# Two-layer transformer block with gating, differential attention and a recurrent scan

A Trainium2 kernel in Tile, and a series of changes to it. Each change is traced through the code, then its result is given.

Each of the two layers normalizes and modulates the tokens, projects them in column blocks on the Tensor engine, runs a gating branch, a recurrent scan branch and differential attention, and applies the output projection. The operands of the projections and of the scores are split into high and low float32r parts, and three products are accumulated in PSUM. In `attention` a software pipeline over (head, token tile) units computes scores for unit `i`, combines the two softmaxes of unit `i-1`, transposes unit `i-2` through `pt` tiles into `PT`, and multiplies unit `i-3` by `v`. Weights, `vh`, `pc` and `PT` share the eight slots of tag `W`, and intermediates pass between phases through DRAM tiles. The framework derives the semaphores from tile accesses, while `ch` adds issue-order edges within the Tensor, Vector and Scalar engines.

## The inputs

The reference program's inputs, by name, type and shape:

~~~text
x: float32 [1, 1024, 1024]
c: float32 [1, 1024]
ctx: float32 [1, 256, 1024]
c_ctx: float32 [1024]
w_ada: float32 [2, 1024, 3072]
b_ada: float32 [2, 3072]
norm_w: float32 [2, 1024]
w_in: float32 [2, 1024, 3856]
w_out: float32 [2, 1024, 1024]
a_ln_w: float32 [2, 256]
a_ws: float32 [2, 4, 128, 128]
a_bs: float32 [2, 4, 128]
b_lam: float32 [2, 4, 64]
b_subln_w: float32 [2, 128]
c_conv_w: float32 [2, 5, 768]
c_a_log: float32 [2, 2, 4]
c_dt_bias: float32 [2, 2, 4]
c_norm_w: float32 [2, 64]
final_norm_w: float32 [1024]
~~~

## The kernel

This version passes the check below. Parts that the changes do not touch are left out, as marked.

~~~python
import math
import numpy as np
import concourse.bass as bass
import concourse.tile as tile
from concourse import mybir
F32 = mybir.dt.float32
F32R = mybir.dt.float32r
AF = mybir.ActivationFunctionType
ALU = mybir.AluOpType
AX = mybir.AxisListType
PSUM = bass.MemoryType.PSUM
DRAM = bass.MemoryType.DRAM
P = 128
DM = 1024
KC = 8
NCTX = 256
NTOK = 1280
NT = 10
EPS = 1e-6
LAYERS = 2
NAW = 14
CU, CV, CZ = 0, 256, 512
BQ, BK, BV, BZ = 768, 1280, 1792, 2304
GQ, GK, GV, GZ = 2816, 3072, 3328, 3584
def shape_constants():
# ... lines 26 to 41 left out
    cos = np.tile(np.cos(ang).astype(np.float32), (4, 1))
    sin = np.tile((np.sin(ang) * sign[:, None]).astype(np.float32), (4, 1))
    return {"masks": np.ascontiguousarray(masks), "cossin": np.ascontiguousarray(np.stack([cos, sin], axis=1))}
def build(tc, A, out, dbg=None, stop=None):
    nc = tc.nc
    V, S, G, T = nc.vector, nc.scalar, nc.gpsimd, nc.tensor
    from contextlib import ExitStack
    es = ExitStack()
    const = es.enter_context(tc.tile_pool(name="const", bufs=1))
    big = es.enter_context(tc.tile_pool(name="big", bufs=1))
    dram = es.enter_context(tc.tile_pool(name="dram", bufs=1, space=DRAM))
    def dma(o, i):
        nc.sync.dma_start(out=o, in_=i)
    def dmar(o, i):
        nc.gpsimd.dma_start(out=o, in_=i)
    def dr(name, shape, dt=F32):
        return dram.tile(shape, dt, name=name)
    def slot(shape, dt=F32, name="s"):
        return big.tile(shape, dt, tag="S", bufs=8, name=name, padded_shape=None)
    def wslot(shape, dt=F32, name="w"):
        return big.tile(shape, dt, tag="W", bufs=8, name=name)
    def t2(shape, dt=F32, name="t2"):
        return big.tile(shape, dt, tag="T2", bufs=5, name=name)
    def sm(shape, name="sm"):
        return big.tile(shape, F32, tag="sm", bufs=14, name=name)
    def smg(shape, name="smg"):
        return big.tile(shape, F32, tag="smg", bufs=8, name=name)
    def bc(ap, n, axis):
        shp = list(ap.shape)
        shp.insert(axis, n)
        return ap.unsqueeze(axis).to_broadcast(shp)
    ident = const.tile([P, 128], F32, name="ident")
    dma(ident, A["masks"][:, 0:128])
    mhalf = const.tile([P, 17], F32, name="mhalf")
    G.memset(mhalf[:, 0:16], -0.5)
    G.memset(mhalf[:, 16:17], -1.0)
    def pair(t, st, key, load=None):
        if t % 2 == 0:
            st[key] = t2([P, 2, 256], name=key)
            if load is not None:
                dma(st[key], load[t:t + 2].rearrange("t p c -> p t c"))
        return st[key][:, t % 2]
    def put(t, st, key, dst):
        if t % 2:
            dma(dst[t - 1:t + 1].rearrange("t p c -> p t c"), st[key])
    def rsq(o, i):
        n = i.shape[-1]
        G.tensor_tensor(out=o, in0=i, in1=mhalf[:, 0:n], op=ALU.pow)
    def affine(o, i, a, b):
        V.tensor_scalar(out=o, in0=i, scalar1=float(a), scalar2=float(b), op0=ALU.mult, op1=ALU.add)
    cact = const.tile([P, KC, 2], F32, name="cact")
    cf = const.tile([P, 16], F32, name="cf")
    ones = const.tile([P, 1], F32, name="ones")
    G.memset(ones, 1.0)
    W = Ws = [None, None]
    def cond_consts(ps):
        rows = t2([16, 128], name="crow")
        dma(rows[0:8], A["c"].rearrange("o (k p) -> (o k) p", p=P))
        dma(rows[8:16], A["c_ctx"].rearrange("(k p) -> k p", p=P))
        pt = ps.tile([P, 512], F32, tag="g", name="ptc0")
        T.transpose(pt[:, 0:16], rows, ident[0:16, 0:16])
        th = cf
        S.activation(out=th, in_=pt[:, 0:16], func=AF.Tanh, scale=0.5)
        V.scalar_tensor_tensor(out=th, in0=th, scalar=1.0, in1=pt[:, 0:16], op0=ALU.add, op1=ALU.mult)
        V.tensor_scalar(out=th, in0=th, scalar1=0.5, scalar2=None, op0=ALU.mult)
        V.tensor_copy(cact.rearrange("p k w -> p w k"), th.rearrange("p (w k) -> p w k", w=2))
    def layer_consts(l, ps):
        W = {}
# ... lines 110 to 114 left out
        pt = ps.tile([P, 512], F32, tag="g", name="ptrow")
        T.transpose(pt[:, 0:66], rows, ident[0:66, 0:66])
        cols = const.tile([P, 66], F32, name=f"cols{l}")
# ... lines 118 to 121 left out
        W["sc"] = const.tile([P, KC, 2], F32, name=f"sc{l}")
        W["sh"] = const.tile([P, KC, 2], F32, name=f"sh{l}")
        W["gate"] = dr(f"gate{l}", [2, DM])
        W["bs"] = const.tile([P, 4], F32, name=f"bs{l}")
        V.tensor_scalar(out=W["bs"], in0=cols[:, 62:66], scalar1=0.5, scalar2=None, op0=ALU.mult)
        return W
    def layer_consts2(l, W, ps, gp):
        lw = gp.tile([P, 256], F32, tag="lnw", bufs=1, name=f"lnw{l}")
        dma(lw, A["a_ln_w"][l].partition_broadcast(P))
        W["lnw"] = lw
        sw = gp.tile([P, 128], F32, tag="subw", bufs=1, name=f"subw{l}")
# ... lines 133 to 137 left out
        cw = gp.tile([P, 64], F32, tag="cnw", bufs=1, name=f"cnw{l}")
# ... lines 139 to 141 left out
        dtb = gp.tile([P, 8], F32, tag="dtb", bufs=1, name=f"dtb{l}")
        dma(dtb, A["c_dt_bias"][l].rearrange("d h -> (d h)").partition_broadcast(P))
        W["dtb"] = dtb
        al = gp.tile([P, 8], F32, tag="alog", bufs=1, name=f"alog{l}")
# ... lines 146 to 157 left out
        nl = const.tile([P, 1], F32, tag="nlam", name=f"nlam{l}")
# ... lines 159 to 161 left out
    def layer_ws(l, W, ps, gp):
        ws = t2([P, 4, 128], name="wsraw")
        dma(ws, A["a_ws"][l].rearrange("g i j -> i g j"))
        pt = ps.tile([P, 512], F32, tag="g", name="ptws")
        for g in range(4):
            T.transpose(pt[:, g * 128:(g + 1) * 128], ws[:, g, :], ident)
        W["wsT"] = gp.tile([P, 4, 128], F32, tag="wsT", bufs=1, name=f"wsT{l}")
        S.activation(out=W["wsT"].rearrange("p g i -> p (g i)"), in_=pt, func=AF.Copy, scale=0.5)
    def ada_gen(l, ps, alloc, parts, depth):
        steps = [(part, k) for part in parts for k in range(KC)]
        raws = []
        def load():
            if len(raws) < len(steps):
                part, k = steps[len(raws)]
                raw = alloc(F32, "aw")
                dma(raw, A["w_ada"][l][k * 128:(k + 1) * 128, part * 1024:(part + 1) * 1024])
                raws.append(raw)
# ... lines 179 to 182 left out
        for i, (part, k) in enumerate(steps):
            if k == 0:
                pr = ps.tile([P, 512], F32, tag="g", name="pada")
# ... lines 186 to 189 left out
            if k == KC - 1:
                a = alloc(F32, "arow", [2, 1024])
                if part < 2 and pt is None:
                    pt = ps.tile([P, 512], F32, tag="g", name="padT")
# ... lines 194 to 209 left out
    def ada_mod(W, pt):
        pv = pt[:, 0:32].rearrange("p (c w) -> p c w", w=2)
        bA = W["bada"]
        V.tensor_tensor(out=W["sh"], in0=pv[:, 0:8, :], in1=bc(bA[:, 0:8], 2, 2), op=ALU.add)
        V.tensor_tensor(out=W["sc"], in0=pv[:, 8:16, :], in1=bc(bA[:, 8:16], 2, 2), op=ALU.add)
        V.scalar_tensor_tensor(out=W["sc"], in0=W["sc"], scalar=1.0, in1=bc(W["nw"], 2, 2), op0=ALU.add, op1=ALU.mult)
    def gate_slow(l, ps):
# ... lines 217 to 219 left out
        def load():
            if len(raws) < len(steps):
                h, k = steps[len(raws)]
                raw = t2([P, 512], name="aw2")
                dma(raw, A["w_ada"][l][k * 128:(k + 1) * 128, 2048 + h * 512:2560 + h * 512])
                raws.append(raw)
        load()
        yield
        for n, (h, k) in enumerate(steps):
# ... lines 229 to 238 left out
            if k == KC - 1:
                for w, a in zip(ws, acc):
                    p = ps.tile([P, 512], F32, tag="g", name="pgs")
# ... lines 242 to 261 left out
    def h_group(hT, W, g, xn, ps):
        which = 1 if g == 0 else 0
        for kk in range(4):
            pt = ps.tile([P, 2, 256], F32, tag="g", name="pth")
# ... lines 266 to 270 left out
            for k2 in range(2):
# ... lines 272 to 280 left out
                E = V if k2 else G
                E.tensor_tensor(out=hT[k][:, 1, g * 256:(g + 1) * 256], in0=h32[:, k2, :], in1=hi.bitcast(F32),
                                op=ALU.subtract)
    def wblock(wd, c0, n, perm=False, alloc=wslot, eng=None):
        his, los = [], []
        for hf in range(2):
            raw = alloc([P, 4, n], name="wraw")
            dma(raw, wd[hf * 512:(hf + 1) * 512, c0:c0 + n].rearrange("(k p) c -> p k c", p=P))
            hi = wslot([P, 4, n], F32R, name="whi")
            lo = wslot([P, 4, n], F32R, name="wlo")
            if perm:
                src = raw.rearrange("p k (c s a x) -> p a (k c) s x", s=2, a=2, x=32)
                hv = hi.rearrange("p k (c a s x) -> p a (k c) s x", s=2, a=2, x=32)
                lv = lo.rearrange("p k (c a s x) -> p a (k c) s x", s=2, a=2, x=32)
                for a in range(2):
                    S.copy(hv[:, a], src[:, a])
                    (V if hf else G).tensor_tensor(out=lv[:, a], in0=src[:, a], in1=hv[:, a].bitcast(F32), op=ALU.subtract)
            else:
                S.copy(hi, raw)
                (eng or (G, V)[hf]).tensor_tensor(out=lo, in0=raw, in1=hi.bitcast(F32), op=ALU.subtract)
            his.append(hi)
            los.append(lo)
        return his, los
    def wk(ws, k):
        return ws[k // 4][:, k % 4]
    def col_block(hT, blk, groups, consume, psm, tick=None):
        his, los = blk
        for ct in range(2):
            for t0, n in groups:
                ps = psm.tile([P, 512], F32, tag="mm", name="pscol")
# ... lines 311 to 318 left out
    def tok_block(hT, blk, tiles, n, consume, psm, c0=0, tick=None):
        his, los = blk
        todo = []
        for t in tiles:
            a, b = c0(t) if callable(c0) else (0, n)
            ps = psm.tile([P, 512], F32, tag="mm", name="pstok")
            i = 0
            for wsrc, hl in ((his, 0), (his, 1), (los, 0)):
                for k in range(KC):
                    T.matmul(ps[:, a:b], hT[k][:, hl, t * 128:(t + 1) * 128], wk(wsrc, k)[:, a:b],
                             start=(i == 0), stop=(i == 23))
                    i += 1
            todo.append(consume(t, ps))
            if len(todo) > 2 and todo[-3]:
                todo[-3]()
            if tick:
                tick(1)
        for f in todo[-2:]:
            if f:
                f()
    def gz_setup(l, W, gx):
        tiles = list(range(2, NT)) if l == LAYERS - 1 else list(range(NT))
        gt = gx.tile([P, NT, 16], F32, tag="gates", bufs=1, name="gates")
        def zc_consume(t, ps):
            V.tensor_copy(gt[:, t, :], ps[:, 256:272])
            if t in tiles:
                th = t2([P, 256], name="zth")
                S.activation(out=th, in_=ps[:, 0:256], func=AF.Tanh, scale=0.5)
                V.scalar_tensor_tensor(out=th, in0=th, scalar=1.0, in1=ps[:, 0:256], op0=ALU.add, op1=ALU.mult)
                zv = th.rearrange("p (h d) -> p h d", h=4)
                G.tensor_tensor(out=zv, in0=zv, in1=bc(W["cnw"], 4, 1), op=ALU.mult)
                dma(D[l]["zC"][t], th)
        def run(hT, blk, ts, psm):
            tok_block(hT, blk, ts, 272, zc_consume, psm, c0=lambda t: (0, 272) if t in tiles else (256, 272))
        return gt, run
    def layer(l, W, hT, ps_m, gp, ps_g, D, blk, gt, hook):
# ... lines 355 to 362 left out
        gx, gp = gp, gs.enter_context(tc.tile_pool(name=f"gg{l}", bufs=1, side="right"))
        g2 = ExitStack()
        gk = g2.enter_context(tc.tile_pool(name=f"gk{l}", bufs=1, side="right"))
        masks = gk.tile([P, 384], F32, tag="masks", bufs=1, name="masks")
        dma(masks, A["masks"][:, 128:512])
        cossin = gx.tile([P, 2, 64], F32, tag="cossin", bufs=1, name="cossin")
# ... lines 369 to 371 left out
        mraw = gk.tile([P, 512], F32, tag="g2", bufs=G2, name="mraw")
        dma(mraw[:, 0:384], A["masks"][:, 512:896])
        mr = gk.tile([P, 384], F32R, tag="mr", bufs=1, name="mr")
# ... lines 375 to 377 left out
        beta = gp.tile([P, 2, NT, 4], F32, tag="beta", bufs=1, name="beta")
# ... lines 379 to 382 left out
        nd = gp.tile([P, 3, 32, 32], F32, tag="nd", bufs=1, name="nd")
        nc1 = gp.tile([P, 8, 32], F32, tag="nc1", bufs=1, name="nc1")
        n12 = gp.tile([P, NT, 4, 32], F32, tag="n12", bufs=1, name="n12")
        G.memset(nd[:, 2, 16:32, :], 0.0)
        half = gp.tile([P, 2], F32, tag="half", bufs=1, name="half")
        V.tensor_reduce(out=half, in_=ident.rearrange("p (c b x) -> p b c x", c=2, b=2), axis=AX.XY, op=ALU.add)
        def sml(name):
            return gk.tile([P, NT, 8], F32, tag="g1", bufs=G1, name=name)
# ... lines 391 to 412 left out
        ghr = gk.tile([P, NT, 8], F32R, tag="g8h", bufs=1, name="g8h")
        S.copy(ghr, g8)
        gh = ghr.bitcast(F32)
        gl = gk.tile([P, NT, 8], F32, tag="g8l", bufs=1, name="g8l")
        V.tensor_tensor(out=gl, in0=g8, in1=gh, op=ALU.subtract)
        pe = ps_g.tile([P, 512], F32, tag="g", name="pcum")
# ... lines 419 to 421 left out
        EG = gp.tile([P, 4, NT, 4], F32, tag="EG", bufs=1, name="EG")
        S.activation(out=EG.rearrange("p a t h -> p (a t h)"), in_=pe[:, 0:160], func=AF.Exp)
        EGL = gp.tile([P, 2, NT, 4], F32, tag="EGL", bufs=1, name="EGL")
        LX = 1288
        NJ = 1284
        conv_state = {}
        def conv_finish(ci, X):
            acc = gk.tile([P, NJ], F32, tag="g5", bufs=3, name="cacc")
# ... lines 430 to 436 left out
            for t0, nt, j0 in ((0, 2, 0), (2, 4, 260), (6, 4, 260 + 512))[lo // 260:]:
                pt = ps_g.tile([P, 4, 128], F32, tag="g", name="ptc")
                for i in range(nt):
                    T.transpose(pt[:, i, :], acc[:, j0 + i * 128:j0 + (i + 1) * 128], ident)
                o = gk.tile([P, 4, 128], F32, tag="g2", bufs=G2, name="cout")
# ... lines 442 to 456 left out
        def conv_consume(base):
            def f(ct, t0, n, ps):
                if t0 in (0, 256):
                    X = gk.tile([P, LX], F32, tag="g5", bufs=3, name="convx")
# ... lines 461 to 467 left out
                else:
                    X = conv_state["X"]
# ... lines 470 to 480 left out
        def prep0(t):
            qk = gk.tile([P, 512], F32, tag="g2", bufs=G2, name="qk")
            e0 = 0 if t in tiles else 4
            dma(qk[:, e0 * 64:], D["gk"][t, :, e0 * 64:512])
            return qk, e0
        def prep1(t, qk, e0):
            pt = ps_g.tile([P, 512], F32, tag="g", name="ptqk")
# ... lines 488 to 491 left out
            qkT = gk.tile([P, 512], F32, tag="g2", bufs=G2, name="qkT")
            S.copy(qkT[:, e0 * 64:], pt[:, e0 * 64:])
            Es = []
            for d, (mk, tri, lastc) in enumerate(dirs):
                gms = []
                for eng, gv in ((G, gh), (V, gl)):
                    gm = gk.tile([P, 4, 64], F32R, tag="g1", bufs=G1, name="gm")
                    eng.tensor_tensor(out=gm, in0=bc(tri, 4, 1), in1=bc(gv[:, t, d * 4:d * 4 + 4], 64, 2), op=ALU.mult)
                    gms.append(gm.rearrange("p h i -> p (h i)"))
                pd = ps_g.tile([P, 512], F32, tag="g", name="pd")
# ... lines 502 to 504 left out
                E = gk.tile([P, 512], F32, tag="g2", bufs=G2, name="E")
# ... lines 506 to 509 left out
        def prep2(t, qkT, Es):
            pk = ps_g.tile([P, 2, 256], F32, tag="g", name="pkq")
# ... lines 512 to 518 left out
            for d, (mk, tri, lastc) in enumerate(dirs):
                E = Es[d]
                Nt = gk.tile([P, 256], F32, tag="g1", bufs=G1, name="Nt")
# ... lines 522 to 534 left out
                AQ = gk.tile([P, 2, 256], F32, tag="g2", bufs=G2, name="AQ")
# ... lines 536 to 540 left out
        def solve():
            pf = ExitStack()
            gf = pf.enter_context(tc.tile_pool(name=f"gf{l}", bufs=1, side="right"))
            F = gf.tile([P, 3, 32, 32], F32, name="F")
# ... lines 545 to 547 left out
            bt = gf.tile([P, 4, 32], F32, name="bt")
            bp = gf.tile([P, 2, 32], F32, name="bp")
# ... lines 550 to 563 left out
            for k in range(31, 0, -1):
                n = 32 - k
                tv = gf.tile([P, 3, 256], F32, tag="tmp", bufs=2, name="stmp")[:, :, 0:k * n].rearrange("p s (r c) -> p s r c", r=k)
# ... lines 567 to 576 left out
        def pre(d, t, u):
# ... lines 578 to 581 left out
            WY = u["WY"] = gp.tile([P, 2, 4, 64], F32, tag="wy", bufs=4, name="WY")
# ... lines 583 to 586 left out
            QT = gp.tile([P, 128], F32, tag="qt", bufs=3, name="QT")
            kv = gp.tile([P, 2, 4, 64], F32, tag="g2", bufs=7, name="kv")
# ... lines 589 to 592 left out
            if t in tiles:
                AQ = u["AQ"] = gp.tile([P, 2, 256], F32, tag="g2", bufs=7, name="AQr")
                dma(AQ.rearrange("p c x -> p (c x)"), D["AQ"][d, t])
            yield
            pl = ps_g.tile([P, 512], F32, tag="g", name="pl2")
# ... lines 598 to 607 left out
            pl2 = ps_g.tile([P, 512], F32, tag="g", name="pl3")
# ... lines 609 to 619 left out
            ke = gp.tile([P, 4, 64], F32, tag="g1", bufs=G1, name="ke")
# ... lines 621 to 623 left out
            pw = ps_g.tile([P, 512], F32, tag="g", name="pw")
# ... lines 625 to 631 left out
        def scan(ts, us):
# ... lines 633 to 639 left out
            for d in halves:
                if second[d]:
                    o2[d] = gp.tile([P, 256], F32, tag="g1", bufs=G1, name="otb")
                    dma(o2[d], D["oF"][ts[d]])
                    zt[d] = gp.tile([P, 256], F32, tag="g1", bufs=G1, name="zt")
                    dma(zt[d], D["zC"][ts[d]])
            ot = [gp.tile([P, 256], F32, tag="fin", bufs=2, name="ot") for d in halves] if live else None
            def each(ps, lhs, rhs):
                for h in range(4):
                    for d in halves:
                        T.matmul(ps[R[d], h * 64:h * 64 + 64], lhs(d, h), rhs(d)[:, h * 64:h * 64 + 64], start=True, stop=True)
            for n in range(2):
                R, O = (side(n), side(1 - n)), (side(1 - n), side(n))
                VS, Sd = [None, None], [None, None]
                for d in halves:
                    if "VS" not in prevs[d]:
                        VS[d] = gp.tile([P, 256], F32, tag=f"vs{d}", bufs=2, name="VS")
# ... lines 657 to 660 left out
                    Sd[d] = gp.tile([P, 4, 64], F32, tag="sd", bufs=2, name="Sd")
                    G.tensor_tensor(out=Sd[d][R[d]], in0=VS[d][O[d]].rearrange("p (h x) -> p h x", h=4),
                                    in1=bc(EGL[O[d], d, ts[d], :], 64, 2), op=ALU.mult)
                ch = (n, 1 - n)
                pA = ps_g.tile([P, 512], F32, tag="g", name="pA")
                each(pA, lambda d, h: us[d]["WY"][:, ch[d], h, :], lambda d: VS[d])
                for d in halves:
                    S.copy(VS[d][R[d]], pA[R[d], 0:256])
                yield
                pS = ps_g.tile([P, 512], F32, tag="g", name="pS")
                each(pS, lambda d, h: us[d]["kt"][R[d], h, :], lambda d: VS[d][R[d]])
                for d in halves:
                    VN = gp.tile([P, 256], F32, tag=f"vs{d}", bufs=2, name="VS")
                    V.tensor_tensor(out=VN[R[d]], in0=Sd[d][R[d]].rearrange("p h x -> p (h x)"), in1=pS[R[d], 0:256], op=ALU.add)
                    prevs[d]["VS"] = VN
                if live:
                    po = ps_g.tile([P, 512], F32, tag="g", name="po")
                    each(po, lambda d, h: us[d]["AQ"][:, ch[d], h * 64:h * 64 + 64], lambda d: VS[d])
                    for d in halves:
                        S.copy(ot[d][R[d]], po[R[d], 0:256])
                yield
            if not live:
# ... lines 683 to 699 left out
        def run(*gens):
            for g in gens:
                if g is not None:
                    next(g, None)
        qks = [prep0(0), prep0(1)]
        ps1 = prep1(0, *qks[0])
        for t in range(NT):
            if t + 2 < NT:
                qks.append(prep0(t + 2))
            nxt = prep1(t + 1, *qks[t + 1]) if t + 1 < NT else None
            prep2(t, *ps1)
            ps1 = nxt
        g2.close()
        gm = gs.enter_context(tc.tile_pool(name=f"gm{l}", bufs=1, side="right"))
        M = gm.tile([P, 3, 32, 32], F32, name="M")
        solve()
        gp = gs.enter_context(tc.tile_pool(name=f"gn{l}", bufs=1, side="right"))
# ... lines 717 to 738 left out
        def av_consume(t, ps):
# ... lines 740 to 746 left out
            if t % 2 == 0:
                av["vn"] = t2([P, 512], name="vn")
            vn = av["vn"]
            V.tensor_scalar(out=vn[:, t % 2 * 256:t % 2 * 256 + 256], in0=ps[:, 0:256], scalar1=mv[:, 0:1], scalar2=rs,
                            op0=ALU.subtract, op1=ALU.mult)
            def later():
                p2 = ps_m.tile([P, 512], F32, tag="mm", name="psA")
                vg = vn.rearrange("p (t g d) -> p t g d", t=2, g=4)
                for g in range(4):
                    T.matmul(p2[:, g * 128:(g + 1) * 128].rearrange("p (t d) -> p t d", t=2), W["wsT"][:, g, :], vg[:, :, g, :],
                             start=True, stop=True)
                V.tensor_tensor(out=vg, in0=p2.rearrange("p (g t d) -> p t g d", t=2, g=4),
                                in1=bc(W["lnw"].rearrange("p (g d) -> p g d", g=4), 2, 1), op=ALU.mult)
                for tt in range(2):
                    G.tensor_tensor(out=vg[:, tt], in0=vg[:, tt], in1=bc(W["bs"], 64, 2), op=ALU.add)
                dma(D["sA"][t - 1:t + 1].rearrange("t p c -> p t c"), vn.rearrange("p (t c) -> p t c", t=2))
            return later if t % 2 else None
        def au_consume(t, ps):
            u = pair(t, av, "us", D["sA"])
            V.tensor_tensor(out=u, in0=u, in1=ps[:, 0:256], op=ALU.mult)
            put(t, av, "us", D["uA"])
        def az_consume(t, ps):
            th = pair(t, av, "zta")
            S.activation(out=th, in_=ps[:, 0:256], func=AF.Tanh, scale=0.5)
            V.scalar_tensor_tensor(out=th, in0=th, scalar=1.0, in1=ps[:, 0:256], op0=ALU.add, op1=ALU.mult)
            pair(t, av, "usz", D["uA"])
            if t % 2:
                G.tensor_tensor(out=av["zta"], in0=av["zta"], in1=av["usz"], op=ALU.mult)
            put(t, av, "zta", D["y"][:, :, 0:256])
        def rope_consume(base, dst, qscale):
            def f(ct, t0, n, ps):
                r = t2([P, 512], name="rr")
                la = max(0, NCTX - t0)
                if la:
                    S.copy(r[:, 0:la], ps[:, 0:la])
                m = n - la
                lt0 = t0 + la - NCTX
                xs = t2([P, 512], name="xs")
                V.stream_shuffle(xs[:, 0:m], ps[:, la:n], [(i + 16) % 32 for i in range(32)])
                nr = m // 64
                for a in range(2):
                    pr = slice(a * 64, a * 64 + 64)
                    for (eng, w, dst_, src) in ((V, 0, r[pr, la:n], ps[pr, la:n]), (G, 1, xs[pr, 0:m], xs[pr, 0:m])):
                        if a == 0:
# ... lines 791 to 798 left out
                V.scalar_tensor_tensor(out=r[:, 0:n], in0=r[:, 0:n], scalar=qscale, in1=xs[:, 0:n],
                                       op0=ALU.mult, op1=ALU.subtract)
                for hl, src in ((0, xs), (1, r)):
                    dma(dst[base + ct, hl, :, t0:t0 + n], src[:, 0:n])
            return f
        def bv_consume(off):
            def f(t, ps):
                S.copy(pair(t, av, "vt"), ps[:, 0:256])
                put(t, av, "vt", D["vB"][:, :, off:off + 256])
            return f
        def bz_consume(off):
            def f(t, ps):
                th = pair(t, av, "ztb")
                S.activation(out=th, in_=ps[:, 0:256], func=AF.Tanh, scale=0.5)
                V.scalar_tensor_tensor(out=th, in0=th, scalar=1.0, in1=ps[:, 0:256], op0=ALU.add, op1=ALU.mult)
                if t % 2:
                    zv = av["ztb"].rearrange("p t (h d) -> p (t h) d", h=2)
                    G.tensor_tensor(out=zv, in0=zv, in1=bc(W["subw"], 4, 1), op=ALU.mult)
                put(t, av, "ztb", D["zB"][:, :, off:off + 256])
            return f
# ... lines 819 to 821 left out
        for c0, f in ((CV, av_consume), (CU, au_consume), (CZ, az_consume)):
            tok_block(hT, wblock(wd, c0, 256), tiles, 256, f, ps_m)
        spec = []
        for hb in range(2):
            spec += [(BV, hb, tiles0, False), (BZ, hb, tiles, False), (BK, hb, groups, True), (BQ, hb, groups_q, True)]
        blks = [wblock(wd, spec[0][0], 256)]
        tick = None
        for i, (c0, hb, ts, perm) in enumerate(spec):
            if i + 1 < len(spec):
                c1, h1, _, p1 = spec[i + 1]
                blks.append(wblock(wd, c1 + h1 * 256, 256, perm=p1))
            if i == (3 if l == 0 else 4):
                tick, head0 = hook()
            if i == 4:
                head0()
            if perm:
                f = rope_consume(2 * hb, D["k"] if c0 == BK else D["q"], 1.0 if c0 == BK else -0.125)
                col_block(hT, blks[i], ts, f, ps_m, tick)
            else:
                tok_block(hT, blks[i], ts, 256, (bv_consume if c0 == BV else bz_consume)(hb * 256), ps_m, tick=tick)
        if tick:
            tick(100)
    def load_head(l, D, heads, h, alloc=slot):
        q0 = NCTX if l == LAYERS - 1 else 0
        q = alloc([P, 2, NTOK], F32R, name="qst")
        k = alloc([P, 2, NTOK], F32R, name="kst")
        for s in range(2):
            for a in range(2):
                o, i = slice(s * 64 + a * 32, s * 64 + a * 32 + 32), slice(a * 64 + s * 32, a * 64 + s * 32 + 32)
                dmar(k[o], D["k"][h, :, i].rearrange("w p n -> p w n"))
                dmar(q[o, :, q0:], D["q"][h, :, i, q0:].rearrange("w p n -> p w n"))
        v = wslot([P, NT, 128], name="vh")
        dma(v, D["vB"][:, :, h * 128:(h + 1) * 128].rearrange("t p c -> p t c"))
        heads[h] = (q, k, v)
    def attention(l, W, D, psc, ps1, heads, switch, wstep, zp):
        last = l == LAYERS - 1
        tiles = list(range(2, NT)) if last else [2, 3, 0, 4, 5, 1, 6, 7, 8, 9]
        def load_z(u):
            z = u["z"] = zp.tile([P, 128], F32, tag="zt", bufs=3, name="zt")
            dma(z, D["zB"][u["t"], :, u["h"] * 128:(u["h"] + 1) * 128])
        last_on = {}
        def ch(i):
            p = last_on.get(i.ins.engine)
            if p is not None:
                tc.add_manual_dep(i.ins, p.name, mybir.DependencyInfo(
                    mybir.DependencyClass.NoSync, mybir.DependencyReason.DATA), reason="order")
            last_on[i.ins.engine] = i.ins
        def score(u):
            h, t = u["h"], u["t"]
            q, k, v = heads[h]
            nk = u["nk"] = NCTX if t < 2 else NTOK
            st = u["st"] = big.tile([P, 12], F32, tag="ast", bufs=8, name="ast")
            ex = u["ex"] = slot([P, 2, NTOK], name="ex")
            sc = psc.tile([P, 2, 1536], F32, tag="sc", bufs=1, name="sc")
            for k0 in range(0, nk, 512):
                n = min(512, nk - k0)
                for i, (a, b) in enumerate(((0, 0), (0, 1), (1, 0))):
                    for s in range(2):
                        r = slice(s * 64, s * 64 + 64)
                        ch(T.matmul(sc[:, s, k0:k0 + n], q[r, a, t * 128:(t + 1) * 128], k[r, b, k0:k0 + n],
                                    start=(i == 0), stop=(i == 2)))
            for s in range(2):
                ch(V.tensor_scalar(out=ex[:, s, 0:nk], in0=sc[:, s, 0:nk], scalar1=1.0, scalar2=None, op0=ALU.mult,
                                   op1=ALU.min, accum_out=st[:, 2 + s:3 + s]))
        def expo(u):
            nk, st, ex = u["nk"], u["st"], u["ex"]
            for s in range(2):
                ch(S.activation(out=ex[:, s, 0:nk], in_=ex[:, s, 0:nk], func=AF.Exp, scale=-1.0, bias=st[:, 2 + s:3 + s],
                                accum_out=st[:, s:s + 1]))
        def combine(u):
            nk, st, ex = u["nk"], u["st"], u["ex"]
            ch(V.reciprocal(st[:, 4:5], st[:, 1:2]))
            ch(V.tensor_scalar(out=st[:, 5:6], in0=st[:, 0:1], scalar1=W["nlam"], scalar2=st[:, 4:5], op0=ALU.mult, op1=ALU.mult))
            pc = u["pc"] = wslot([P, NTOK], name="pc")
            ch(V.scalar_tensor_tensor(out=pc[:, 0:nk], in0=ex[:, 1, 0:nk], scalar=st[:, 5:6], in1=ex[:, 0, 0:nk],
                                      op0=ALU.mult, op1=ALU.add))
            G.tensor_tensor(out=st[:, 7:8], in0=st[:, 0:1], in1=st[:, 0:1], op=ALU.mult)
        def flip(u, j):
            nkt, pc = u["nk"] // 128, u["pc"]
            if j == 0:
                u["PT"] = wslot([P, NT, 128], name="PT")
            k0 = (0, 4, 6)[j]
            n = min(nkt, (4, 6, 10)[j]) - k0
            if n <= 0 and j != 1:
                return
            u["bank"] = pt = ps1.tile([P, 4, 128], F32, tag="pt", bufs=2, name="ptp")
            for i in range(n):
                ch(T.transpose(pt[:, i, :], pc[:, (k0 + i) * 128:(k0 + i + 1) * 128], ident))
            if n > 0:
                ch(S.copy(u["PT"][:, k0:k0 + n], pt[:, 0:n]))
        def pv(u, bank):
            h, t, nk, PT = u["h"], u["t"], u["nk"], u["PT"]
            v = heads[h][2]
            nkt = nk // 128
            u["o"] = o = bank[:, 2, :]
            for i in range(nkt):
                ch(T.matmul(o, PT[:, i, :], v[:, i, :], start=(i == 0), stop=(i == nkt - 1)))
        def finish(u):
            h, t, st, z, o = u["h"], u["t"], u["st"], u["z"], u["o"]
            y0 = t2([P, 128], name="y0")
            ch(S.copy(y0, o))
            y = t2([P, 128], name="yb")
            ch(S.activation(out=y, in_=y0, func=AF.Square, accum_out=st[:, 6:7]))
            G.tensor_scalar(out=st[:, 7:8], in0=st[:, 7:8], scalar1=128 * EPS, scalar2=st[:, 6:7], op0=ALU.mult, op1=ALU.add)
            rsq(st[:, 8:9], st[:, 7:8])
            G.tensor_tensor(out=y0, in0=y0, in1=z, op=ALU.mult)
            G.tensor_tensor(out=y, in0=y0, in1=st[:, 8:9].to_broadcast([P, 128]), op=ALU.mult)
            dma(D["y"][t, :, 256 + h * 128:256 + (h + 1) * 128], y)
        units = [{"h": h, "t": t} for h in range(4) for t in tiles]
        n = len(units)
        at = lambda i: units[i] if 0 <= i < n else None
        i0 = len(tiles) + 2
        for i in range(n + 2 + 1):
            u, f, w, c = at(i), at(i - 2), at(i - 2 - 1), at(i - 1)
            if u:
                score(u)
            if f:
                load_z(f)
                flip(f, 0)
                flip(f, 1)
            if u:
                expo(u)
            if c:
                combine(c)
            if w:
                pv(w, f["bank"] if f else ps1.tile([P, 4, 128], F32, tag="pt", bufs=2, name="ptp"))
            if f:
                flip(f, 2)
            if w:
                finish(w)
            if u:
                if u["t"] == (4 if l == 0 else 3) and u["h"] < 3:
                    load_head(l, D, heads, u["h"] + 1)
            if i == i0:
                switch()
            for j in range(16):
                if i == i0 + 1 + j * (n - i0 - 2) // 16:
                    wstep(j)
    def load_wout(l, gp, wt, raws, step):
        half = lambda n: slice(n % 2 * 512, n % 2 * 512 + 512)
        if step + 1 < 2 * KC:
            n = step + 1
            raws.append(t2([P, 512], name="wor"))
            dmar(raws[n], A["w_out"][l][n // 2 * 128:(n // 2 + 1) * 128, half(n)])
        if step < 0:
            return
        if step % 2 == 0:
            wt.append(gp.tile([P, 2, DM], F32R, tag="wo", bufs=KC, name="wo"))
        w, cs = wt[step // 2], half(step)
        G.tensor_copy(w[:, 0, cs], raws[step])
        G.tensor_tensor(out=w[:, 1, cs], in0=raws[step], in1=w[:, 0, cs].bitcast(F32), op=ALU.subtract)
    def out_pre(D, t, xsrc, ps):
        yt = wslot([P, DM], name="yt")
        dma(yt, D["y"][t])
        yT = [wslot([P, KC, 128], F32R, name=f"yT{i}") for i in range(2)]
        for k0 in (0, 4):
            pt = ps.tile([P, 4, 128], F32, tag="g", name="pty")
            for i in range(4):
                T.transpose(pt[:, i, :], yt[:, (k0 + i) * 128:(k0 + i + 1) * 128], ident)
            S.copy(yT[0][:, k0:k0 + 4], pt)
            V.tensor_tensor(out=yT[1][:, k0:k0 + 4], in0=pt, in1=yT[0][:, k0:k0 + 4].bitcast(F32), op=ALU.subtract)
        x = wslot([P, DM], name="xr")
        dma(x, xsrc)
        return yT, x
    def out_main(W, wo, t, pre, psm):
        yT, x = pre
        gr = W["gate_sb"][1 if t < 2 else 0]
        for nh in range(2):
            cs = slice(nh * 512, (nh + 1) * 512)
            po = psm.tile([P, 512], F32, tag="mm", name="pout")
            i = 0
            for a, b in ((0, 0), (1, 0), (0, 1)):
                for k in range(KC):
                    T.matmul(po, yT[a][:, k, :], wo[k][:, b, cs], start=(i == 0), stop=(i == 23))
                    i += 1
            tm = t2([P, 512], name="tm")
            V.tensor_tensor(out=tm, in0=po, in1=gr[:, cs], op=ALU.mult)
            V.tensor_tensor(out=x[:, cs], in0=x[:, cs], in1=tm, op=ALU.add)
        return x
    xin = [A["ctx"][0, t * 128:(t + 1) * 128] if t < 2 else A["x"][0, (t - 2) * 128:(t - 1) * 128] for t in range(NT)]
    def mkD(l):
        D = {}
        for name, shape, dt in (("gk", [NT, P, 768], F32), ("AQ", [2, NT, P, 512], F32),
                                ("zC", [NT, P, 256], F32), ("sA", [NT, P, 256], F32), ("uA", [NT, P, 256], F32), ("oF", [NT, P, 256], F32), ("y", [NT, P, DM], F32),
                                ("vB", [NT, P, 512], F32), ("zB", [NT, P, 512], F32), ("q", [4, 2, P, NTOK], F32),
                                ("k", [4, 2, P, NTOK], F32), ("x", [NT, P, DM], F32)):
            D[name] = dr(f"{name}{l}", shape, dt)
        return D
    D = [mkD(l) for l in range(LAYERS)]
    def psum_pools(l):
        e = ExitStack()
        return e, e.enter_context(tc.tile_pool(name=f"psm{l}", bufs=3, space=PSUM)), \
            e.enter_context(tc.tile_pool(name=f"psg{l}", bufs=5, space=PSUM))
# ... lines 1015 to 1017 left out
    gp = e1.enter_context(tc.tile_pool(name="gp0", bufs=1, side="right"))
    with tc.tile_pool(name="st", bufs=1, side="right") as st:
        hT = [slot([P, 2, NTOK], F32R, name="hT") for _ in range(KC)]
        xs = []
        bufs = {"arow": 2}
        junk = lambda: st.tile([P, 512], F32, tag="sqj", bufs=1, name="sqj")
        def al(dt, tag, shp=[P, 1024]):
            if tag == "aw":
                return st.tile([P, 1088], F32, tag="aw", bufs=NAW, name="aw")[:, 0:1024]
            return st.tile(shp, dt, tag=tag, bufs=bufs[tag], name=tag)
        def ldn(t):
            x = al(F32, "aw")
            dma(x, xin[t])
            xs.append(x)
            norm_scale(x, junk)
        cond_consts(ps)
# ... lines 1034 to 1042 left out
        blk = wblock(A["w_in"][0], GZ, 272, eng=G, alloc=lambda shp, name: st.tile(
# ... lines 1044 to 1050 left out
        for g in range(5):
            if g < 4:
                h_group(hT, W[0], g + 1, xs[2 * g + 2:2 * g + 4], ps)
                for t in range(2 * g + 8, min(2 * g + 10, NT)):
                    ldn(t)
            gz(hT, blk, (2 * g, 2 * g + 1), psm)
    for l in range(LAYERS):
        e3 = ExitStack()
        if l > 0:
            e1 = ExitStack()
            gp = e1.enter_context(tc.tile_pool(name=f"gp{l}", bufs=1, side="right"))
# ... lines 1062 to 1065 left out
        def hook():
            ga = e1.enter_context(tc.tile_pool(name=f"ga{l}", bufs=1, side="right"))
            if l > 0:
                return None, lambda: load_head(l, D[l], heads, 0, lambda shp, dt, name: ga.tile(
                    shp, dt, tag="h0", bufs=2, name=name))
            abufs = {"aw": 7, "arow": 2}
            aw = lambda dt, tag, shp=[P, 1024]: ga.tile(shp, dt, tag=tag, bufs=abufs[tag], name=tag)
            head0 = lambda: load_head(l, D[l], heads, 0, lambda shp, dt, name: ga.tile(shp, dt, tag="h0", bufs=2, name=name))
            gen = ada_gen(1, psg, aw, (0, 1), 4) if l == 0 else None
            gen2 = ada_gen(l, psg, aw, (2,), 3) if l == 0 else None
            def tick(n):
                for _ in range(n):
                    for g in (gen, gen2):
                        if g is not None and next(g, 0) is None:
                            break
            return tick, head0
        layer(l, W[l], hT, psm, gp, psg, D[l], blk, gt, hook)
        e2.close()
        wo, wraws, gos = [], [], []
        def wstep(n):
            load_wout(l, gos[0], wo, wraws, n)
        def switch():
            e1.close()
            go = e3.enter_context(tc.tile_pool(name=f"go{l}", bufs=1, side="right"))
            gos.append(go)
            W[l]["gate_sb"] = {}
            for w in ((0, 1) if l == 0 else (0,)):
                gsb = go.tile([P, DM], F32, tag=f"gate{w}", name=f"gsb{w}")
                dma(gsb, W[l]["gate"][w].partition_broadcast(P))
                W[l]["gate_sb"][w] = gsb
            wstep(-1)
        with tc.tile_pool(name=f"ps1{l}", bufs=1, space=PSUM) as ps1, tc.tile_pool(name=f"psc{l}", bufs=1, space=PSUM) as psc, \
                tc.tile_pool(name=f"zt{l}", bufs=1) as zp:
            attention(l, W[l], D[l], psc, ps1, heads, switch, wstep, zp)
        with e3:
            e2, psm, psg = psum_pools(l + 1)
            if l == 0:
                hT = [slot([P, 2, NTOK], F32R, name="hT") for _ in range(KC)]
                xs, pr = [], out_pre(D[l], 0, xin[0], psg)
                for t in range(NT):
                    nx = out_pre(D[l], t + 1, xin[t + 1], psg) if t + 1 < NT else None
                    x = out_main(W[l], wo, t, pr, psm)
                    pr = nx
                    dma(D[0]["x"][t], x)
                    norm_scale(x)
                    xs.append(x)
                    if t % 2 == 0 and t > 0:
                        h_group(hT, W[1], t // 2 - 1, xs[t - 2:t], psg)
                h_group(hT, W[1], 4, xs[8:10], psg)
                blk = wblock(A["w_in"][1], GZ, 272)
            else:
                fw = slot([P, DM], name="fw")
                dma(fw, A["final_norm_w"].partition_broadcast(P))
                pr = out_pre(D[l], 2, D[0]["x"][2], psg)
                for t in range(2, NT):
                    nx = out_pre(D[l], t + 1, D[0]["x"][t + 1], psg) if t + 1 < NT else None
                    x = out_main(W[l], wo, t, pr, psm)
                    pr = nx
                    norm_scale(x, fw=fw)
                    for cs in (slice(0, 512), slice(512, 1024)):
                        dma(out[0, (t - 2) * 128:(t - 1) * 128, cs], x[:, cs])
    e2.close()
    if dbg is not None:
        dbg(locals())
    es.close()
class psm_alias:
    def __init__(self, pool):
        self.pool = pool
    def tile(self, shape, dt, tag=None, name=None, **kw):
        return self.pool.tile(shape, dt, tag="mm", name=name, **kw)
_INS = ["x", "c", "ctx", "c_ctx", "w_ada", "b_ada", "norm_w", "w_in", "w_out", "a_ln_w", "a_ws", "a_bs", "b_lam",
        "b_subln_w", "c_conv_w", "c_a_log", "c_dt_bias", "c_norm_w", "final_norm_w"]
def kernel(**inputs):
    import concourse.bacc as bacc
    from concourse.bass_utils import run_bass_kernel_spmd as run
    nc = bacc.Bacc("TRN2", target_bir_lowering=False, num_devices=1)
    arrays = {n: np.ascontiguousarray(inputs[n]) for n in _INS}
    arrays.update(shape_constants())
    A = {n: nc.dram_tensor(f"in_{n}", a.shape, mybir.dt.from_np(a.dtype), kind="ExternalInput").ap() for n, a in arrays.items()}
    out = nc.dram_tensor("out_0", (1, 1024, 1024), F32, kind="ExternalOutput").ap()
    with tile.TileContext(nc, schedule_with_timeline_sim=True) as tc:
        build(tc, A, out)
    r = run(nc, [{f"in_{n}": a for n, a in arrays.items()}], core_ids=[0])
    return r.results[0]["out_0"]
~~~

## The check

Each version is built for the chip and then run in the instruction-level simulator with its race detector on. The run must end, and the outputs must be finite and agree with the reference within bounds. A version can fail by a data race (a PSUM bank conflict among them), a semaphore race, a deadlock, NaN or inf, wrong values, a read of memory that it has not written, or a refusal by the build. The simulator fills memory that was never written with NaN and refuses most reads of bytes that still belong to an earlier tile. Tile gives a tile its slot at its first write; tiles of one tag take their slots in the order in which the code first writes them, while other ready work may be reordered; a deadlock over slots is found when the kernel is built.

## Change 1, to the kernel above

~~~diff
--- before.py
+++ after.py
@@ -822,8 +822,10 @@
         for c0, f in ((CV, av_consume), (CU, au_consume), (CZ, az_consume)):
             tok_block(hT, wblock(wd, c0, 256), tiles, 256, f, ps_m)
         spec = []
+        spec += [(BV, hb, tiles0, False) for hb in range(2)]
         for hb in range(2):
-            spec += [(BV, hb, tiles0, False), (BZ, hb, tiles, False), (BK, hb, groups, True), (BQ, hb, groups_q, True)]
+            spec += [(BK, hb, groups, True), (BQ, hb, groups_q, True)]
+        spec += [(BZ, hb, tiles, False) for hb in range(2)]
         blks = [wblock(wd, spec[0][0], 256)]
         tick = None
         for i, (c0, hb, ts, perm) in enumerate(spec):
@@ -872,11 +874,14 @@
             nk = u["nk"] = NCTX if t < 2 else NTOK
             st = u["st"] = big.tile([P, 12], F32, tag="ast", bufs=8, name="ast")
             ex = u["ex"] = slot([P, 2, NTOK], name="ex")
-            sc = psc.tile([P, 2, 1536], F32, tag="sc", bufs=1, name="sc")
-            for k0 in range(0, nk, 512):
-                n = min(512, nk - k0)
+            sc = psc.tile([P, 2, NTOK], F32, tag="sc", bufs=1, name="sc")
+            cols = [[(0, 512), (512, 512), (1024, 256)], [(0, 256), (256, 512), (768, 512)]]
+            if nk < NTOK:
+                cols = [[(0, nk)]] * 2
+            for j in range(len(cols[0])):
                 for i, (a, b) in enumerate(((0, 0), (0, 1), (1, 0))):
-                    for s in range(2):
+                    for s in (1, 0):
+                        k0, n = cols[s][j]
                         r = slice(s * 64, s * 64 + 64)
                         ch(T.matmul(sc[:, s, k0:k0 + n], q[r, a, t * 128:(t + 1) * 128], k[r, b, k0:k0 + n],
                                     start=(i == 0), stop=(i == 2)))
@@ -900,11 +905,13 @@
             nkt, pc = u["nk"] // 128, u["pc"]
             if j == 0:
                 u["PT"] = wslot([P, NT, 128], name="PT")
-            k0 = (0, 4, 6)[j]
-            n = min(nkt, (4, 6, 10)[j]) - k0
-            if n <= 0 and j != 1:
+            k0 = (0, 2, 6)[j]
+            n = min(nkt, (2, 6, 10)[j]) - k0
+            if n <= 0:
                 return
-            u["bank"] = pt = ps1.tile([P, 4, 128], F32, tag="pt", bufs=2, name="ptp")
+            pt = ps1.tile([P, 4, 128], F32, tag="pt", bufs=3, name="ptp")
+            if j == 0:
+                u["bank"] = pt
             for i in range(n):
                 ch(T.transpose(pt[:, i, :], pc[:, (k0 + i) * 128:(k0 + i + 1) * 128], ident))
             if n > 0:
@@ -937,17 +944,14 @@
                 score(u)
             if f:
                 load_z(f)
-                flip(f, 0)
-                flip(f, 1)
+                for j in range(3):
+                    flip(f, j)
             if u:
                 expo(u)
             if c:
                 combine(c)
             if w:
-                pv(w, f["bank"] if f else ps1.tile([P, 4, 128], F32, tag="pt", bufs=2, name="ptp"))
-            if f:
-                flip(f, 2)
-            if w:
+                pv(w, f["bank"] if f else ps1.tile([P, 4, 128], F32, tag="pt", bufs=3, name="ptp"))
                 finish(w)
             if u:
                 if u["t"] == (4 if l == 0 else 3) and u["h"] < 3:
@@ -958,18 +962,19 @@
                 if i == i0 + 1 + j * (n - i0 - 2) // 16:
                     wstep(j)
     def load_wout(l, gp, wt, raws, step):
-        half = lambda n: slice(n % 2 * 512, n % 2 * 512 + 512)
-        if step + 1 < 2 * KC:
-            n = step + 1
-            raws.append(t2([P, 512], name="wor"))
-            dmar(raws[n], A["w_out"][l][n // 2 * 128:(n // 2 + 1) * 128, half(n)])
+        if step % 2 or step < 0:
+            k = (step + 1) // 2
+            if k < KC:
+                raws.append(wslot([P, DM], name="wor"))
+                dmar(raws[k], A["w_out"][l][k * 128:(k + 1) * 128])
         if step < 0:
             return
         if step % 2 == 0:
             wt.append(gp.tile([P, 2, DM], F32R, tag="wo", bufs=KC, name="wo"))
-        w, cs = wt[step // 2], half(step)
-        G.tensor_copy(w[:, 0, cs], raws[step])
-        G.tensor_tensor(out=w[:, 1, cs], in0=raws[step], in1=w[:, 0, cs].bitcast(F32), op=ALU.subtract)
+        w, raw = wt[step // 2], raws[step // 2]
+        cs = slice(step % 2 * 512, step % 2 * 512 + 512)
+        G.tensor_copy(w[:, 0, cs], raw[:, cs])
+        G.tensor_tensor(out=w[:, 1, cs], in0=raw[:, cs], in1=w[:, 0, cs].bitcast(F32), op=ALU.subtract)
     def out_pre(D, t, xsrc, ps):
         yt = wslot([P, DM], name="yt")
         dma(yt, D["y"][t])
~~~

The change reorders the projection blocks, packs `sc` into five banks, regroups the `flip` transposes over three `pt` buffers before `pv`, and loads `w_out` rows whole through `wslot`. Two things are to be checked: whether the eight `W` slots suffice for `wor` beside the live `vh`, `pc` and `PT` tiles, and whether each accumulation group in the bank shared by both halves of `sc` stays intact.

Tag `W` has `bufs=8`. `wstep(-1)` loads `raws[0]` and each odd step up to 13 loads the next row: two `wor`. `flip(f, 0)` opens a `PT` while `w` still holds one: two. The flips finish with the `pc` of `f` before `combine(c)` writes another: one. In the last layer `load_head` comes at `t == 3`, while `w` uses the previous head: three `vh`. The sum is eight, which fits.

A half of `sc` is 1280 fp32 columns and a bank 512, so the third bank holds columns 1024-1279 of half 0 and 0-255 of half 1. Half 1 accumulates there at `j = 0`, half 0 at `j = 2`; the first group has ended, so the flags are right. But `r` puts their operands at partitions 64 and 0, two row tiles. The Trainium skill (PSUM — Partial Sum Buffer) makes software keep different row tiles from accessing one bank together.

Eight matmuls and no wait separate the two writes: `ch` adds only `NoSync` edges, and `V.tensor_scalar` reads after all eighteen. The first unit, `t = 2`, races.

Verdict: it fails with a data race.

Result: the version failed with a data race.

~~~text
PsumBankConflict: PSUM bank conflict (core 0): PE WRITE(sc_8021) and the earlier PE WRITE(sc_8021) both use PSUM bank 5, partitions 0-31, and nothing orders them: the earlier instruction is PE instruction #4576 and engine PE is only synchronized with PE instructions through #4499. PSUM collision: two Tensor Engine matmuls from different row tiles (stationary operands at SBUF partitions 64 and 0, tiling mode 64x128) write the same PSUM bank quadrant (partitions 0-127 and 0-127) without ordering. The PE array runs different row tiles of one tiling mode concurrently; on trn2 this is NRT error 1004 (PSUM_COLLISION) at 4 or more fp32 columns per matmul and silently wrong sums at 1-2 columns. Order the two with a semaphore wait, or put them on different banks. (neuron-cc's scheduler fences such pairs, in a pass concourse does not run; Tile serializes the accesses to each PSUM bank.)
[cut]
~~~

## Change 2, to the kernel above

~~~diff
--- before.py
+++ after.py
@@ -822,8 +822,10 @@
         for c0, f in ((CV, av_consume), (CU, au_consume), (CZ, az_consume)):
             tok_block(hT, wblock(wd, c0, 256), tiles, 256, f, ps_m)
         spec = []
+        spec += [(BV, hb, tiles0, False) for hb in range(2)]
         for hb in range(2):
-            spec += [(BV, hb, tiles0, False), (BZ, hb, tiles, False), (BK, hb, groups, True), (BQ, hb, groups_q, True)]
+            spec += [(BK, hb, groups, True), (BQ, hb, groups_q, True)]
+        spec += [(BZ, hb, tiles, False) for hb in range(2)]
         blks = [wblock(wd, spec[0][0], 256)]
         tick = None
         for i, (c0, hb, ts, perm) in enumerate(spec):
@@ -913,13 +915,15 @@
             h, t, nk, PT = u["h"], u["t"], u["nk"], u["PT"]
             v = heads[h][2]
             nkt = nk // 128
-            u["o"] = o = bank[:, 2, :]
+            u["o"] = o = bank[:, 0, :]
             for i in range(nkt):
                 ch(T.matmul(o, PT[:, i, :], v[:, i, :], start=(i == 0), stop=(i == nkt - 1)))
-        def finish(u):
+        def finish(u, f):
             h, t, st, z, o = u["h"], u["t"], u["st"], u["z"], u["o"]
             y0 = t2([P, 128], name="y0")
             ch(S.copy(y0, o))
+            if f:
+                flip(f, 2)
             y = t2([P, 128], name="yb")
             ch(S.activation(out=y, in_=y0, func=AF.Square, accum_out=st[:, 6:7]))
             G.tensor_scalar(out=st[:, 7:8], in0=st[:, 7:8], scalar1=128 * EPS, scalar2=st[:, 6:7], op0=ALU.mult, op1=ALU.add)
@@ -945,13 +949,15 @@
                 combine(c)
             if w:
                 pv(w, f["bank"] if f else ps1.tile([P, 4, 128], F32, tag="pt", bufs=2, name="ptp"))
-            if f:
+            if w:
+                finish(w, f)
+            elif f:
                 flip(f, 2)
-            if w:
-                finish(w)
             if u:
                 if u["t"] == (4 if l == 0 else 3) and u["h"] < 3:
                     load_head(l, D, heads, u["h"] + 1)
+            if i == i0 - 4:
+                wstep(-1)
             if i == i0:
                 switch()
             for j in range(16):
@@ -1083,7 +1089,7 @@
         e2.close()
         wo, wraws, gos = [], [], []
         def wstep(n):
-            load_wout(l, gos[0], wo, wraws, n)
+            load_wout(l, gos[0] if gos else None, wo, wraws, n)
         def switch():
             e1.close()
             go = e3.enter_context(tc.tile_pool(name=f"go{l}", bufs=1, side="right"))
@@ -1093,7 +1099,6 @@
                 gsb = go.tile([P, DM], F32, tag=f"gate{w}", name=f"gsb{w}")
                 dma(gsb, W[l]["gate"][w].partition_broadcast(P))
                 W[l]["gate_sb"][w] = gsb
-            wstep(-1)
         with tc.tile_pool(name=f"ps1{l}", bufs=1, space=PSUM) as ps1, tc.tile_pool(name=f"psc{l}", bufs=1, space=PSUM) as psc, \
                 tc.tile_pool(name=f"zt{l}", bufs=1) as zp:
             attention(l, W[l], D[l], psc, ps1, heads, switch, wstep, zp)
~~~

The change reorders the projection blocks, moves the `pv` output to `bank[:, 0, :]`, issues `flip(f, 2)` inside `finish` after the `y0` copy, and starts the first `wor` load four iterations before `switch`. Two things are to be checked: whether the transposes in column 0 are copied to `PT` before `pv` overwrites them, and whether `wstep(-1)` needs nothing that `switch` has yet to create.

`flip(f, 1)` runs before `pv` and leaves the second `pt` tile in `u["bank"]`. With `nkt` of ten it transposes key tiles 4 and 5 into columns 0 and 1, and `ch(S.copy(u["PT"][:, k0:k0 + n], pt[:, 0:n]))` reads both. `pv` writes column 0 of that tile later in the code, so the tracked write-after-read dependency holds its first matmul until the copy is done. With `nkt` of two, `n` is -2 and the tile holds no transposes. `flip(f, 2)` opens its own `pt` after the `y0` copy, so nothing else enters the bank while `pv` accumulates; the `elif f:` branch covers the iteration without `w`.

`wstep(-1)` runs at `i0 - 4`, which is 8 or 6, with `gos` empty and `gp` therefore `None`. `load_wout` appends one `t2` tile, issues its DMA and returns before `gp.tile`. Steps 0 to 15 begin at `i0 + 1`, after `switch` has filled `gos`. `T2` has five slots; two `wor`, `y0` and `yb` take four.

Verdict: it passes the check.

Result: the version passed the check.

## Change 3, on top of change 2

~~~diff
--- before.py
+++ after.py
@@ -822,10 +822,8 @@
         for c0, f in ((CV, av_consume), (CU, au_consume), (CZ, az_consume)):
             tok_block(hT, wblock(wd, c0, 256), tiles, 256, f, ps_m)
         spec = []
-        spec += [(BV, hb, tiles0, False) for hb in range(2)]
         for hb in range(2):
-            spec += [(BK, hb, groups, True), (BQ, hb, groups_q, True)]
-        spec += [(BZ, hb, tiles, False) for hb in range(2)]
+            spec += [(BV, hb, tiles0, False), (BZ, hb, tiles, False), (BK, hb, groups, True), (BQ, hb, groups_q, True)]
         blks = [wblock(wd, spec[0][0], 256)]
         tick = None
         for i, (c0, hb, ts, perm) in enumerate(spec):
@@ -902,15 +900,16 @@
             nkt, pc = u["nk"] // 128, u["pc"]
             if j == 0:
                 u["PT"] = wslot([P, NT, 128], name="PT")
-            k0 = (0, 4, 6)[j]
-            n = min(nkt, (4, 6, 10)[j]) - k0
-            if n <= 0 and j != 1:
+            k0 = j * 4
+            n = min(nkt - k0, 4)
+            if n <= 0:
                 return
-            u["bank"] = pt = ps1.tile([P, 4, 128], F32, tag="pt", bufs=2, name="ptp")
+            pt = ps1.tile([P, 4, 128], F32, tag="pt", bufs=2, name="ptp")
+            if j == 0:
+                u["bank"] = pt
             for i in range(n):
                 ch(T.transpose(pt[:, i, :], pc[:, (k0 + i) * 128:(k0 + i + 1) * 128], ident))
-            if n > 0:
-                ch(S.copy(u["PT"][:, k0:k0 + n], pt[:, 0:n]))
+            ch(S.copy(u["PT"][:, k0:k0 + n], pt[:, 0:n]))
         def pv(u, bank):
             h, t, nk, PT = u["h"], u["t"], u["nk"], u["PT"]
             v = heads[h][2]
~~~

The change restores the earlier projection order and regroups `flip` into key tiles of four, four and two, with `u["bank"]` now the first group's `pt` tile. Two things are to be checked: whether the two `pt` buffers can serve three groups while `pv` still holds the first one's bank, and whether `u["bank"]` is set and its transposes copied out before `pv` writes, for `nkt` of two and ten.

`flip(f, 0)` and `flip(f, 1)` take the two `pt` buffers, and each ends with an `S.copy` into `PT`. `pv` then writes the first one, and `ch(S.copy(y0, o))` reads it. Only after that copy does `finish` issue `flip(f, 2)`. By then the second buffer's sole reader is an earlier Scalar copy, and the first buffer's last reader is the `y0` copy. Neither copy depends on the third group, so a slot comes free, and the next iteration's `flip(f, 0)` finds its slot in the same way. No circle forms.

`u["bank"]` is set when `j == 0`, where `n` is 4 for `nkt` of ten and 2 for `nkt` of two, so the early return never skips it. The copy to `PT[:, 0:4]` or `PT[:, 0:2]` precedes `pv` in the code and reads the tile that `pv` writes, so the tracked dependency makes the matmul wait. The groups cover 4 + 4 + 2 key tiles, or 2, all written one iteration before that unit's own `pv`.

Verdict: it passes the check.

Result: the version passed the check.

## Change 4, on top of change 3

~~~diff
--- before.py
+++ after.py
@@ -822,8 +822,10 @@
         for c0, f in ((CV, av_consume), (CU, au_consume), (CZ, az_consume)):
             tok_block(hT, wblock(wd, c0, 256), tiles, 256, f, ps_m)
         spec = []
+        spec += [(BV, hb, tiles0, False) for hb in range(2)]
         for hb in range(2):
-            spec += [(BV, hb, tiles0, False), (BZ, hb, tiles, False), (BK, hb, groups, True), (BQ, hb, groups_q, True)]
+            spec += [(BK, hb, groups, True), (BQ, hb, groups_q, True)]
+        spec += [(BZ, hb, tiles, False) for hb in range(2)]
         blks = [wblock(wd, spec[0][0], 256)]
         tick = None
         for i, (c0, hb, ts, perm) in enumerate(spec):
@@ -921,8 +923,6 @@
             h, t, st, z, o = u["h"], u["t"], u["st"], u["z"], u["o"]
             y0 = t2([P, 128], name="y0")
             ch(S.copy(y0, o))
-            if f:
-                flip(f, 2)
             y = t2([P, 128], name="yb")
             ch(S.activation(out=y, in_=y0, func=AF.Square, accum_out=st[:, 6:7]))
             G.tensor_scalar(out=st[:, 7:8], in0=st[:, 7:8], scalar1=128 * EPS, scalar2=st[:, 6:7], op0=ALU.mult, op1=ALU.add)
~~~

The change puts both `BV` blocks first and both `BZ` blocks last in `spec`, and removes the `flip(f, 2)` call from `finish`. Two things are to be checked: whether `vB`, `k` and `q` of head 0 are written before `head0` loads them at `i == 4`, and whether every key tile of `PT` that `pv` reads is written for each unit.

`spec` is now BV0, BV1, BK0, BQ0, BK1, BQ1, BZ0, BZ1. `head0()` stands before block 4 is computed, and blocks 0 to 3 have written both halves of `vB` and, with base 0, `k` and `q` of heads 0 and 1. The loads read those DRAM tiles and depend on the writes. `hook()` sets `head0` at `i` of 3 or 4, above the call. This place holds.

`flip` with `j = 2` writes `PT[:, 8:10]` when `nkt` is ten. The only remaining call is under `elif f:`, taken when `w` is absent. At `i = 2` that serves unit 0. At `i = 3`, `f` is unit 1 (`t = 3`) and `w` is unit 0, so `finish(w, f)` runs and ignores `f`.

Unit 1's `PT` thus has key tiles 0 to 7 written, 4096 of 5120 bytes per partition. At `i = 4` `pv` loops to `nkt` = 10 and reads `PT[:, 8, :]`. Those bytes of the recycled `W` slot were never written for this tile, so the read is refused; a chip would add stale data into `o`.

Verdict: it reads memory that it has not written, or goes out of bounds.

Result: the version read memory that it had not written, or went out of bounds.

~~~text
RuntimeError: Attempt to read data for sbuf tensor PT_8136 (id: 863) accessed memory that's potentially conflicting with
  - whi_317 (line 62, 
~~~
